# Two-layer transformer trunk with sparse attention, gated linear attention and expert layers

A Trainium2 kernel in Tile, and a series of changes to it. Each change is traced through the code, then its result is given.

The kernel runs two layers over 512 tokens: a mixer (sparse attention, then gated linear attention), an output projection with norm and routing, and 32 experts taken in eight groups of four. Large fp32 buffers are blocks of a hand-managed arena of 45184 columns per partition. `Block.v` places one tensor per dtype on a block's bytes, and small tiles come from rotating pools. The operands of `mm3` are split into F32R `hi` and `lo` parts and multiplied in three products. In `moe`, `gather` fills `xe` for one group, `expert_hidden` reads it, and the rows are scattered to `Y` or combined in place. The scheduler orders the engines from the recorded reads and writes of the same bytes.

## The inputs

The reference program's inputs, by name, type and shape:

~~~text
x: float32 [1, 512, 1024]
mem: float32 [1, 256, 1024]
positions: int32 [1, 512]
dsa_w_in: float32 [1, 1024, 3144]
dsa_idx_k_g: float32 [1, 64]
dsa_idx_k_b: float32 [1, 64]
gla_w_in: float32 [1, 1024, 2576]
gla_w_gate: float32 [1, 16, 384]
gla_b_gate: float32 [1, 384]
gla_norm_g: float32 [1, 192]
w_mem_kv: float32 [2, 1024, 512]
w_out: float32 [2, 1024, 1024]
ln1_g: float32 [2, 1024]
ln1_b: float32 [2, 1024]
ln2_g: float32 [2, 1024]
ln2_b: float32 [2, 1024]
moe_w_group: float32 [2, 1024, 4]
moe_b_group: float32 [2, 4]
moe_w_router: float32 [2, 4, 1024, 8]
moe_b_router: float32 [2, 4, 8]
moe_w13: float32 [2, 4, 8, 1024, 512]
moe_w2: float32 [2, 4, 8, 256, 1024]
~~~

## The kernel

This version passes the check below. Parts that the changes do not touch are left out, as marked.

~~~python
import itertools
import math
from contextlib import ExitStack, contextmanager, nullcontext
import numpy as np
import concourse.bass as bass
import concourse.tile as tile
from concourse import mybir
from concourse._compat import with_exitstack
F32 = mybir.dt.float32
F32R = mybir.dt.float32r
BF16 = mybir.dt.bfloat16
I32 = mybir.dt.int32
AF = mybir.ActivationFunctionType
OP = mybir.AluOpType
AX = mybir.AxisListType
P = 128
S = 512
NT = S // P
D = 1024
KD = D // P
HD = 64
DSA_H = 12
IDX_H = 8
TOPK = 128
NMEM = 256
MEM_H = 4
GH, GDK, GDV, GR = 4, 96, 192, 16
GATE_TAU = 16.0
NE = 32
FF = 256
CAP = 64
QE = 4
NBLK = S // CAP - 1
MAXBLK = 16
OVF_AT = (2, 0)
LIST_AT = (0, 0)
LAG = 2
LAGS = ((5, 5, 4, 4), (3, 2, 2, 2))
UNG = 1
IBUF = 2
KVC = 6
IS = ((6, 0, 0), (7, 0, 0), (5, 1, 0), (0, 1, 0), (0, 0, 1), (0, 0, 2))
KV1A = 1
PL = (0, 0, 0, 0, 0, 0)
RP = ()
SP = ()
CORD = 1
CPIN = 0
FILL = 1
FPIN = 0
LNP = ((2, 2, 2, 2), (2, 2, 2, 2))
ADDE = (0, 1, 0, 1)
YPE = (1, 1, 1, 1)
MIX0 = 2
KV_AT = (4, 1)
PRI = (0, 0, 0, 0)
LEAST = 512
PKEEP = (1024, 1024)
INPL = (0, 1)
OPS = 1
OAHEAD = 0
PK0 = ()
KEEP = {}
ALPHA = 4.0 ** 0.25
LN_EPS = 1e-5
RMS_EPS = 1e-6
NEG = -1.0e30
TAKEN = -3.0e38
TAKEN_T = -2.0e38
PAD = 3.0e38
C_QI, C_KI, C_WI, C_QM = 2304, 2816, 2880, 2888
TWO_PI = 2.0 * math.pi
ARENA = 44 * 1024 + 128
CONST_COLS = {}
# ... lines 75 to 104 left out
CONSTS = _const_pack()
class Block:
    def __init__(self, arena, off, n):
        self.arena, self.off, self.n, self.aps = arena, off, n, {}
    def v(self, *shape, dt=F32, parts=P, at=0):
        n = math.prod(shape)
        if dt not in self.aps:
            self.aps[dt] = self.arena.place(self.off, self.n, dt)
        ap = self.aps[dt][:parts, at:at + n]
        if len(shape) > 1:
            names = "abcd"[:len(shape)]
            ap = ap.rearrange(f"p ({' '.join(names)}) -> p {' '.join(names)}",
                              **{c: k for c, k in zip(names[:-1], shape[:-1])})
        return ap
    def free(self):
        self.arena.put(self)
class Arena:
    UNIT = 32
    def __init__(self, nc, n):
        self.nc, self.count, self.now = nc, 0, 0
        self.base = -(-nc.sbuf_base // 32) * 32
        nc.alloc_sbuf_tensor("arena", [P, n + 8], F32)
        self.age = np.zeros(n // self.UNIT, np.int64)
        self.used = np.zeros(n // self.UNIT, bool)
    def place(self, off, n, dt):
        self.count += 1
        return self.nc.alloc_sbuf_tensor_at(f"blk{self.count}", [P, n], dt, offset=self.base + 4 * off).ap()
    def get(self, n, low=False):
        u = -(-n // self.UNIT)
        best = None
        edge = np.flatnonzero(np.diff(np.concatenate(([True], self.used, [True])).astype(int)))
        for lo, hi in zip(edge[::2], edge[1::2]):
            for i in sorted({*range(lo, hi - u + 1, u), *range(hi - u, lo - 1, -u)}):
                k = (0 if low else int(self.age[i:i + u].max()), int(i))
                if best is None or k < best:
                    best = k
        if best is None:
            raise MemoryError(f"{n} of {self.room()} free")
        i = best[1]
        self.used[i:i + u] = True
        return Block(self, i * self.UNIT, u * self.UNIT)
    def many(self, count, n, low=False):
        try:
            a = self.get(count * n, low)
# ... lines 149 to 153 left out
    def room(self):
        return int((~self.used).sum()) * self.UNIT
    def put(self, b, old=False):
        self.now += not old
        i, u = b.off // self.UNIT, b.n // self.UNIT
# ... lines 159 to 163 left out
    def __init__(self, arena, n, count):
        self.blocks = arena.many(count, n)
# ... lines 166 to 168 left out
    def free(self, n=None):
        for _ in range(n or len(self.blocks)):
            self.blocks.pop(0).free()
class Mix:
    SK = 6
    def __init__(self, arena):
        self.arena, self.tiles, self.cols = arena, None, {}
# ... lines 176 to 187 left out
    def at(self, k, i):
        if k < self.SK:
            return tuple(self.tiles[i][j].v(P, dt=F32R, at=k * P) for j in range(2))
        return tuple(b.v(P, dt=F32R, at=i * P) for b in self.cols[k])
def run(steps, n=None):
    r = None
    for r in itertools.islice(steps, n):
        pass
    return r
class Trunk:
    def __init__(self, ctx, tc, ins, out, dbg=None, stop=None):
        self.ctx, self.tc, self.nc = ctx, tc, tc.nc
        self.ins, self.out, self.dbg, self.stop = ins, out, dbg or {}, stop
    def dump(self, name, ap):
        if name in self.dbg:
            self.nc.sync.dma_start(self.dbg[name], ap)
    def pools(self):
        tc, ctx = self.tc, self.ctx
        e = ctx.enter_context
        self.const = e(tc.tile_pool(name="const", bufs=1))
        self.ar = Arena(self.nc, ARENA)
        self.pp = e(tc.tile_pool(name="pp", bufs=1))
        self.sm = e(tc.tile_pool(name="sm", bufs=3))
        self.ps = e(tc.tile_pool(name="ps", bufs=1, space=bass.MemoryType.PSUM))
        self.dram = e(tc.tile_pool(name="dram", bufs=1, space=bass.MemoryType.DRAM))
    @contextmanager
    def phase(self, name):
        with self.tc.tile_pool(name=name, bufs=2, reuse_waits="tile") as p:
            self.wk = p
            yield
    @contextmanager
    def in_order(self):
        bb = self.nc.cur_bb
        ins = bb.bb.instructions
        last = ins[-1]
        yield
        assert self.nc.cur_bb is bb
        start = next(k for k in reversed(range(len(ins))) if ins[k] is last) + 1
        prev = {}
        for i in ins[start:]:
            if i.engine in prev:
                self.tc.add_manual_dep(i, prev[i.engine].name, mybir.DependencyInfo(
                    mybir.DependencyClass.NoSync, mybir.DependencyReason.DATA), reason="in_order")
            prev[i.engine] = i
    def mm(self, shape, dt=F32):
        return self.ps.tile(shape, dt, name="mm", tag="mm", bufs=2)
    def sc(self, shape, dt=F32):
        return self.ps.tile(shape, dt, name="sc", tag="sc", bufs=2)
    def tr(self, shape, dt=F32):
        return self.ps.tile(shape, dt, name="tr", tag="tr", bufs=2)
    def pv(self, shape, dt=F32):
        return self.ps.tile(shape, dt, name="pv", tag="pv", bufs=2)
    def c(self, name):
        o, n = CONST_COLS[name]
        return self.cpack[:, o:o + n]
    def split(self, raw, hi, lo, eng=None):
        self.nc.scalar.activation(hi, raw, AF.Copy)
        (eng or self.nc.vector).tensor_sub(lo, raw, hi.bitcast(F32))
    def split_piece(self, view, n, q, kp=2, to=None):
        if not to and self.place in INPL:
            return self.split_later(view, n, q, kp)()
        raw = self.ar.get(kp * n)
        self.nc.sync.dma_start(raw.v(kp, n), view[:, kp * q:kp * (q + 1), :])
        hi, lo = to or (self.ar.get(kp * n), self.ar.get(kp * n))
        self.split(raw.v(kp * n), hi.v(kp * n, dt=F32R), lo.v(kp * n, dt=F32R))
        raw.free()
        return hi, lo, n, kp
    def split_later(self, view, n, q, kp):
        raw = self.ar.get(kp * n)
        self.nc.sync.dma_start(raw.v(kp, n), view[:, kp * q:kp * (q + 1), :])
        def rest():
            hi = self.ar.get(kp * n)
            self.split(raw.v(kp * n), hi.v(kp * n, dt=F32R), raw.v(kp * n, dt=F32R))
            return hi, raw, n, kp
        return rest
    def split_pieces(self, view, n, kp=2):
        return [self.split_piece(view, n, q, kp) for q in range(KD // kp)]
    def piece(self, pieces, k, c0=0, c1=None):
        hi, lo, n, kp = pieces[k // pieces[0][3]]
        at = (k % kp) * n + c0
        w = (n if c1 is None else c1) - c0
        return hi.v(w, dt=F32R, at=at), lo.v(w, dt=F32R, at=at)
    def free_pieces(self, pieces):
        for hi, lo, _, _ in pieces:
            hi.free()
            lo.free()
    def mm3(self, ps, a, b):
        for k in range(KD):
            ah, al = a(k)
            bh, bl = b(k)
            self.nc.tensor.matmul(ps, ah, bh, start=(k == 0), stop=False)
            self.nc.tensor.matmul(ps, ah, bl, start=False, stop=False)
            self.nc.tensor.matmul(ps, al, bh, start=False, stop=(k == KD - 1))
    def load_consts(self):
        nc = self.nc
        self.cpack = self.const.tile([P, CONSTS.shape[1]], F32, name="cpack")
        nc.sync.dma_start(self.cpack, self.ins["consts"])
        self.ident = self.c("ident")
        self.ones_b = self.const.tile([P, P], BF16, name="ones_b")
        nc.gpsimd.memset(self.ones_b, 1.0)
        self.before_b = self.const.tile([P, P], BF16, name="before_b")
        nc.vector.tensor_copy(self.before_b, self.c("before"))
        self.masks = self.const.tile([P, 6, 32], I32, name="masks")
        nc.vector.tensor_copy(self.masks.rearrange("p a b -> p (a b)"), self.c("masks"))
        self.eps = self.const.tile([P, 2], F32, name="eps")
        nc.gpsimd.memset(self.eps[:, 0:1], LN_EPS)
        nc.gpsimd.memset(self.eps[:, 1:2], RMS_EPS)
    def bcast_row(self, src, dst, eng=None):
        n = dst.shape[-1]
        ap = bass.AP(tensor=src.tensor, offset=src.offset, ap=[[0, P], [1, n]])
        return (eng or self.nc.scalar).dma_start(dst, ap)
    NORMS = ("ln1_g", "ln1_b", "ln2_g", "ln2_b")
    def load_norms(self, layer):
        self.rows = self.ar.get(D, low=True)
        for j, n in enumerate(self.NORMS):
            self.nc.sync.dma_start(self.rows.v(D)[32 * j:32 * j + 1], self.ins[n][layer][None, :])
    def spread_norm(self, name, dst):
        j = 32 * self.NORMS.index(name)
        self.nc.gpsimd.partition_broadcast(dst, self.rows.v(D)[j:j + 1])
    def rope_tables(self):
        nc = self.nc
        n = NT * 32
        pi = self.pp.tile([P, NT], I32, name="pos_i")
        nc.sync.dma_start(pi, self.ins["pos"])
        pf = self.pp.tile([P, NT], F32, name="pos_f")
        nc.vector.tensor_copy(pf, pi)
# ... lines 314 to 345 left out
    def rope(self, src, nh, i):
        nc = self.nc
        if nh > 1:
            raw = self.wk.tile([P, nh * HD], F32, name="rope0", tag="rope0")
# ... lines 350 to 352 left out
        t1 = self.wk.tile([P, nh * HD], F32, name="rope1", tag="rope1", bufs=4)
        t2 = self.wk.tile([P, nh * HD], F32, name="rope2", tag="rope2", bufs=1)
# ... lines 355 to 363 left out
    def transposes(self, srcs):
        t = self.tr([P, 4, P])
        for j, s in enumerate(srcs):
            self.nc.tensor.transpose(t[:s.shape[-1], j, :], s, self.ident)
        return t
    def copy_act(self, dst, src):
        self.nc.scalar.activation(dst, src, AF.Copy)
    def mem_kv(self, layer):
        wv = self.ins["w_mem_kv"][layer].rearrange("(k p) c -> p k c", p=P)
        m = self.split_pieces(self.ins["memT"], NMEM, kp=4)
        kv = self.ar.get(4 * NMEM, low=True)
        kmT, vm = kv.v(2, NMEM), kv.v(2, NMEM, at=2 * NMEM)
        for half, dst in enumerate((kmT, vm)):
            w = self.split_pieces(wv[:, :, half * 256:(half + 1) * 256], 256)
            a, b = (m, w) if half else (w, m)
            for j in range(2):
                ps = self.mm([P, 512])
                self.mm3(ps[:, :NMEM], lambda k: self.piece(a, k, j * P, (j + 1) * P), lambda k: self.piece(b, k))
                self.copy_act(dst[:, j, :], ps[:, :NMEM])
                if j:
                    self.free_pieces(w)
                    if half:
                        self.free_pieces(m)
                yield kv, kmT, vm
    def softmax_rows(self, s_ap, n, bias, pr, pool=False):
        nc = self.nc
        mx = self.sm.tile([P, 1], F32, name="mx")
        nm = self.sm.tile([P, 1], F32, name="nm")
        sm = self.sm.tile([P, 1], F32, name="smx")
        if bias is not None:
            src = self.wk.tile([P, 512], F32, name="smask", tag="smask")
# ... lines 395 to 402 left out
        rs = self.sm.tile([P, 1], F32, name="rs")
# ... lines 404 to 480 left out
    def indexer(self, qiT, kiT, wi, bias, acc_b):
# ... lines 482 to 485 left out
        for i in range(1, NT):
            n = (i + 1) * P
            acc = acc_b.v(n, at=(0, 0, 2, 5)[i] * P)
            for h in range(IDX_H):
# ... lines 490 to 495 left out
                else:
                    t = self.wk.tile([P, 512], F32, name="sct", tag="smask")
# ... lines 498 to 504 left out
            for _ in range(TOPK // 8):
                m8 = self.sm.tile([P, 8], F32, name="m8")
# ... lines 507 to 517 left out
    def dsa_layer(self, Y):
# ... lines 519 to 535 left out
        wi = self.pp.tile([P, NT, IDX_H], F32, name="wi")
        def got_qi(half):
            def f(i, ps):
                r = self.rope(ps, 4, i)
                def fin():
                    t = self.transposes([r[:, j * P:(j + 1) * P] for j in range(2)])
                    self.copy_act(qiT[:, 2 * half:2 * half + 2, i * P:(i + 1) * P], t[:, 0:2, :])
                return fin
            return f
        qms, kds = Ring(ar, 256, 4), Ring(ar, P, 4)
        def got_misc(i, ps):
            st = self.sm.tile([P, 6], F32, name="kst")
            mv = self.sm.tile([P, 2], F32, name="kmv")
            nc.vector.bn_stats(st, ps[:, 0:HD])
            nc.vector.bn_aggr(mv, st)
            rstd = self.sm.tile([P, 1], F32, name="krs")
            nc.scalar.activation(rstd, mv[:, 1:2], AF.Sqrt, bias=self.eps[:, 0:1])
            nc.vector.reciprocal(rstd, rstd)
            kn = self.wk.tile([P, HD], F32, name="kn")
# ... lines 555 to 579 left out
            def f(i, ps):
                r = self.rope(ps, 6, i)
                def fin():
                    t = self.transposes([r[:, j * P:(j + 1) * P] for j in range(3)])
                    self.copy_act(dst[:, 3 * half:3 * half + 3, i * P:(i + 1) * P], t[:, 0:3, :])
                return fin
            return f
        def got_v(half):
            def f(i, ps):
                self.copy_act(v[:, i, half * 384:(half + 1) * 384], ps)
# ... lines 590 to 603 left out
            def f():
                run(choice, c)
                run(memory, m)
                if e:
                    run(choice)
                    run(early, e)
# ... lines 610 to 640 left out
    def load_router(self, layer):
        nc = self.nc
        self.gT = gT = self.pp.tile([P, 2, KD], F32, name="gT")
        nc.sync.dma_start(gT, self.ins["ln1T"][layer])
        wr = self.pp.tile([P, KD, 36], F32, name="wr")
        nc.sync.dma_start(wr, self.ins["wr"][layer])
        br = self.pp.tile([P, 36], F32, name="br")
# ... lines 648 to 655 left out
    def post_mixer(self, layer, mix, xsrc, mixer):
        nc, ar, wk = self.nc, self.ar, self.wk
        wr, br = self.router
        lg = self.routing_start()
        wv = self.ins["w_out"][layer].rearrange("(k p) c -> p k c", p=P)
        xb = ar.many(NT, D)
        for i in range(NT):
            nc.sync.dma_start(xb[i].v(D), xsrc[:, i, :])
        N = 256
        st = wk.tile([P, NT, D // N, 6], F32, name="lst", bufs=1)
        def project(c, i, w):
            ps = self.mm([P, 512])
            self.mm3(ps[:, :N], lambda k: mix.at(k, i),
                     lambda k: self.piece(w, k))
            xa = xb[i].v(N, at=c * N)
            nc.vector.scalar_tensor_tensor(xa, xa, ALPHA, ps[:, :N], op0=OP.mult, op1=OP.add)
            nc.vector.bn_stats(st[:, i, c, :], xa)
        def norm(i):
            x = xb[i].v(D)
            mv = self.sm.tile([P, 2], F32, name="lmv")
            nc.vector.bn_aggr(mv, st[:, i])
            rstd = self.sm.tile([P, 1], F32, name="lrs")
# ... lines 678 to 681 left out
        def turn(i):
            x = xb[i].v(D)
            xT = xTs[i] = wk.tile([P, KD, P], F32, name="x1T", bufs=2)
            for h in range(2):
                t = self.transposes([x[:, (4 * h + j) * P:(4 * h + j + 1) * P] for j in range(4)])
                if h or i < NT - 1:
                    self.copy_act(xT[:, 4 * h:4 * h + 4, :], t)
                else:
                    nc.vector.tensor_copy(xT[:, 0:4, :], t)
        def logits(i):
            x, xT = xb[i].v(D), xTs[i]
            ps = self.pv([P, 512])
            for k in range(KD):
                nc.tensor.matmul(ps[:, :36], xT[:, k, :], wr[:, k, :], start=(k == 0), stop=(k == KD - 1))
            nc.vector.tensor_add(lg[:, i, 7:43], ps[:, :36], br)
            self.copy_act(hi[i], x)
            nc.gpsimd.tensor_sub(lo[i], x, hi[i].bitcast(F32))
        NC = D // N
        raw = {}
        def load(*cs):
            for c in cs:
                raw[c] = [self.split_later(wv[:, :, c * N:(c + 1) * N], N, q, 4) for q in range(2)]
        def split(c):
            ws[c] = [f() for f in raw[c]]
        ws = {}
        load(0, 1)
        split(0)
        split(1)
        done = 0
        if mixer:
# ... lines 712 to 719 left out
            load(3)
            split(2)
            self.free_pieces(ws[1])
            split(3)
            done = 2
        else:
            load(2)
        self.prefetch(layer, *PK0)
        for c in range(done, NC):
            w = ws[c]
            if c < NC - 1:
                for i in range(NT):
                    project(c, i, w)
                self.free_pieces(w)
                if not done and c + 2 < NC:
                    split(c + 2)
                    if c + 3 < NC:
                        load(c + 3)
                    self.prefetch(layer, *PKEEP)
                continue
            hb, hi, lo = [], [], [b.v(D, dt=F32R) for b in xb]
            self.prefetch(layer)
            with self.in_order():
                for i in range(NT + 3):
                    if i < NT:
                        project(c, i, w)
                        norm(i)
                        for b in mix.tiles[i]:
                            b.free()
                        hb.append(ar.get(D))
                        hi.append(hb[i].v(D, dt=F32R))
                        self.prefetch(layer, *([D] * (i < NT - 1)))
                    if 0 < i <= NT:
# ... lines 753 to 763 left out
    def routing_start(self):
        nc, pp = self.nc, self.pp
        self.lg = pp.tile([P, NT, 43], F32, name="lg")
        self.em = pp.tile([P, NT, 38], F32, name="em")
        nc.gpsimd.memset(self.lg[:, :, 0:7], PAD)
        nc.gpsimd.memset(self.em[:, :, 0:6], PAD)
        self.top = pp.tile([P, NT, 2, 8], F32, name="top")
        self.Mb = pp.tile([P, NT, NE], BF16, name="Mb")
        self.slm = pp.tile([P, NT, NE], F32, name="slm")
        self.cnt = pp.tile([P, NE], F32, name="cnt")
        return self.lg
    def choose(self, i):
        nc, sm = self.nc, self.sm
        lg, em, g8, e8 = self.lg[:, i], self.em[:, i], self.top[:, i, 0], self.top[:, i, 1]
        gr = sm.tile([P, 11], F32, name="gr")
        er = sm.tile([P, 38], F32, name="er")
        gn = sm.tile([P, 4], F32, name="gn")
# ... lines 781 to 799 left out
    def routing_rows(self):
# ... lines 801 to 804 left out
        ge = sm.tile([P, NT, 4], F32, name="gexp", bufs=1)
        nc.vector.tensor_sub(ge, self.lg[:, :, 7:11], wide(gm, 4))
        nc.scalar.activation(ge, ge, AF.Exp)
        pg = sm.tile([P, NT], F32, name="pg_", bufs=1)
        nc.vector.tensor_reduce(pg, ge, AX.X, OP.add)
        nc.vector.reciprocal(pg, pg)
        ed = sm.tile([P, NT], F32, name="ed", bufs=1)
        nc.vector.tensor_sub(ed, v1[:, :, 0], v0[:, :, 0])
        nc.scalar.activation(ed, ed, AF.Exp)
        dn = sm.tile([P, NT], F32, name="dn", bufs=1)
        nc.vector.tensor_scalar(dn, ed, 1.0, None, op0=OP.add)
        nc.vector.reciprocal(dn, dn)
        wt = sm.tile([P, 2, NT], F32, name="wt", bufs=1)
        nc.vector.tensor_mul(wt[:, 0, :], pg, dn)
        nc.vector.tensor_mul(wt[:, 1, :], wt[:, 0, :], ed)
        E0 = wk.tile([P, NT, NE], F32, name="E0", bufs=1)
        E1 = wk.tile([P, NT, NE], F32, name="E1", bufs=1)
        t = wk.tile([P, NT, NE], F32, name="vt", bufs=1)
        first = sm.tile([P, NT], F32, name="first", bufs=1)
# ... lines 824 to 828 left out
        self.V = V = pp.tile([P, NT, NE, 3], F32R, name="V")
# ... lines 830 to 836 left out
    def overflow_list(self):
        nc, pp = self.nc, self.pp
        tmp = self.wk.tile([P, D], F32, name="ys", tag="ys")
        act = tmp[:, 0:NE * NBLK].rearrange("p (e j) -> p e j", e=NE)
        nc.vector.tensor_tensor(act, self.cnt[:, :, None].to_broadcast([P, NE, NBLK]),
                                self.c("blk64")[:, None, :].to_broadcast([P, NE, NBLK]), OP.is_gt)
        af = act.rearrange("p e j -> p (e j)")
        n = self.sm.tile([P, 1], F32, name="novf")
        nc.vector.tensor_reduce(n, af, AX.X, OP.add)
        self.novf = pp.tile([P, 1], I32, name="novi")
        nc.vector.tensor_copy(self.novf, n)
        nc.vector.tensor_mul(af, af, self.c("blk"))
        top = tmp[:, 224:224 + MAXBLK]
        for r in range(MAXBLK // 8):
            nc.vector.max(top[:, r * 8:(r + 1) * 8], af)
            nc.vector.match_replace(af, top[:, r * 8:(r + 1) * 8], af, -1.0)
        b = tmp[:, 240:240 + MAXBLK]
        nc.vector.tensor_scalar(b, top, -1.0, 1000.0, op0=OP.mult, op1=OP.add)
        nc.vector.tensor_scalar(b, b, float(NE * NBLK - 1), None, op0=OP.min)
        ge = tmp[:, 512:512 + MAXBLK * NE].rearrange("p (b e) -> p b e", b=MAXBLK)
        nc.vector.tensor_tensor(ge, b[:, :, None].to_broadcast([P, MAXBLK, NE]),
                                self.c("blk0")[:, None, :].to_broadcast([P, MAXBLK, NE]), OP.is_ge)
        ex = tmp[:, 256:256 + MAXBLK]
        nc.vector.tensor_reduce(ex, ge, AX.X, OP.add)
        nc.vector.tensor_scalar(ex, ex, -1.0, None, op0=OP.add)
        self.ovf_e = pp.tile([P, MAXBLK], I32, name="ovfe")
        nc.vector.tensor_copy(self.ovf_e, ex)
        off = tmp[:, 272:272 + MAXBLK]
        nc.vector.scalar_tensor_tensor(off, ex, -float(NBLK), b, op0=OP.mult, op1=OP.add)
        nc.vector.tensor_scalar(off, off, float(CAP), float(CAP), op0=OP.mult, op1=OP.add)
        pm = tmp[:, 512:512 + 3 * NT * NE].rearrange("p (e a i) -> p e a i", e=NE, a=3)
        nc.vector.tensor_copy(pm[:, :, 0, :], self.slm.rearrange("p i e -> p e i"))
        nc.vector.tensor_copy(pm[:, :, 1, :], self.V[:, :, :, 0].bitcast(F32).rearrange("p i e -> p e i"))
        nc.vector.tensor_add(pm[:, :, 2, :], *(self.V[:, :, :, j].bitcast(F32).rearrange("p i e -> p e i") for j in (1, 2)))
        self.ovf_pm = self.dram.tile([NE, P, 3 * NT], F32, name="ovf_pm")
        self.ovf_off = self.dram.tile([1, MAXBLK], F32, name="ovf_off")
        nc.gpsimd.dma_start(self.ovf_pm.rearrange("e p i -> p e i"), pm.rearrange("p e a i -> p e (a i)"))
        nc.gpsimd.dma_start(self.ovf_off, off[0:1, :])
# ... lines 875 to 885 left out
    def prefetch(self, layer, *keep):
        try:
            held = [self.ar.get(n) for n in keep]
        except MemoryError:
            return
        self.load_experts(layer)
        for b in held:
            self.ar.put(b, old=True)
# ... lines 894 to 915 left out
    def expert_hidden(self, xe, e4, w13):
# ... lines 917 to 923 left out
        sa = wk.tile([P, P], F32, name="sa")
# ... lines 925 to 927 left out
        aT = wk.tile([P, P], F32, name="aT", bufs=3)
        nc.vector.tensor_copy(aT, t[:, 0, :])
        return aT
    def gather(self, q, hi, lo, meanwhile=()):
        nc, wk = self.nc, self.wk
        W = QE * CAP
        oh = wk.tile([P, NT, W], F32R, name="oh", bufs=1)
# ... lines 935 to 950 left out
        for k2 in range(KD // 2):
            if k2 not in pss:
                pss[k2] = self.mm([P, 2, W])
            ps = pss[k2]
            if q or k2 > 1:
                products(2 * k2)
                products(2 * k2 + 1)
# ... lines 958 to 964 left out
            for kk in range(2):
                k = 2 * k2 + kk
                g, b = self.gT[:, 0, k:k + 1], self.gT[:, 1, k:k + 1]
                if kk:
                    nc.scalar.activation(xe[k], ps[:, kk, :], AF.Identity, bias=b, scale=g)
                else:
                    nc.vector.tensor_scalar(xe[k], ps[:, kk, :], g, b, op0=OP.mult, op1=OP.add)
        pi = self.pv([P, QE // 2, 2, 3])
        for j in range(QE // 2):
# ... lines 974 to 977 left out
        val = self.sm.tile([P, QE // 2, 3], F32, name="val")
        for s in range(2):
            nc.vector.tensor_copy(val[s * CAP:(s + 1) * CAP], pi[s * CAP:(s + 1) * CAP, :, s, :])
        wt = self.sm.tile([P, QE // 2], F32, name="wts")
        nc.vector.tensor_add(wt, val[:, :, 1], val[:, :, 2])
        tmp = self.sm.tile([P, QE // 2], F32, name="slt")
        if q < NE // QE - UNG:
            nc.vector.tensor_scalar(tmp, val[:, :, 0], 0.5, 8192.0, op0=OP.is_lt, op1=OP.mult)
            idx = self.sm.tile([P, QE // 2], I32, name="idx")
            nc.vector.scalar_tensor_tensor(idx, val[:, :, 0], -1.0, tmp, op0=OP.add, op1=OP.add)
            return xe, wt, idx
        nc.vector.tensor_scalar(tmp, val[:, :, 0], S + 0.5, -float(S), op0=OP.is_gt, op1=OP.mult)
        nc.vector.tensor_add(tmp, tmp, val[:, :, 0])
        return xe, wt, tmp
    def moe(self, layer, hi, lo, hb, xb, Y, done):
        nc, wk, ar = self.nc, self.wk, self.ar
        NQ = NE // QE
        scat = []
        got, spread = self.gather(0, hi, lo, (self.routing_rows,)), []
        for q in range(NQ):
            xe, wt, idx = got
            for j in range(QE // 2):
                aTs, ws = [], []
                if j == 1 and q + 1 < NQ:
                    got = self.gather(q + 1, hi, lo)
                if (q, j) == KV_AT and not layer and not KV1A:
                    self.kv = run(self.mem_kv(1))
                if (q, j) == LIST_AT:
                    self.overflow_list()
                if q == NQ - 1 and j == 0:
                    self.xe.free(2)
                late = j == 1 and q + 2 == NQ
                self.prefetch(layer, *([D, D] if late else KEEP.get((q, j), ())))
                if late:
                    self.residual(layer, hb, xb)
                last = q == NQ - 1 and j == QE // 2 - 1
                fill = self.read_back(Y, hb) if last else None
                with self.in_order() if last and FPIN else nullcontext():
                    for s in range(2):
                        e4 = 2 * j + s
                        w = self.loaded.pop((layer, q * QE + e4))
                        aTs.append(self.expert_hidden(xe, e4, w[1].__getitem__))
                        ws.append(w)
                        for blk in w[0][0]:
                            blk.free()
                        if last and FILL == 0:
                            fill(2 * s)
                            fill(2 * s + 1)
                    if last and FILL == 1:
                        for i in range(NT):
                            fill(i)
                if last:
                    self.xe.free()
                local = q >= NQ - UNG
                if local:
                    yb = (ar.get(D), ar.get(D))
                    yh, yl = (b.v(D, dt=F32R) for b in yb)
                else:
                    ys = wk.tile([P, D], F32, name="ys", tag="ys")
# ... lines 1037 to 1052 left out
                if local:
# ... lines 1054 to 1056 left out
                    spread.append((oh, yh, yl, (ohb, *yb)))
                    if q == NQ - 2 and j == 0:
                        continue
                    self.combine(layer, hb, spread, done if last else None)
                    for _, _, _, bs in spread:
                        for b in bs:
# ... lines 1063 to 1065 left out
                if (q, j) == OVF_AT:
                    self.overflow(layer, hi, lo, Y)
                st = nc.gpsimd.indirect_dma_start(
                    out=Y, out_offset=bass.IndirectOffsetOnAxis(ap=idx[:, j:j + 1], axis=0),
                    in_=ys, in_offset=None, bounds_check=2 * S - 1, oob_is_err=False)
                for s in scat:
                    self.tc.declare_no_dep(st.ins, s.ins, reason="rows of other slots")
                scat.append(st)
    def overflow(self, layer, hi, lo, Y):
# ... lines 1075 to 1078 left out
        with tc.For_i(0, count, 1) as n:
            e = nc.values_load(self.ovf_e[0:1, bass.ds(n, 1)], engines=[mybir.EngineType.SP], min_val=0, max_val=NE - 1)
            pm = wk.tile([P, 3, NT], F32, name="opm", bufs=1)
            off = wk.tile([P, 1], F32, name="oof", bufs=1)
# ... lines 1083 to 1102 left out
            val = wk.tile([CAP, 2], F32, name="oval", bufs=1)
            nc.vector.tensor_copy(val, pi[:CAP, 0:2])
            big = wk.tile([CAP, 1], F32, name="obig", bufs=1)
            nc.vector.tensor_scalar(big, val[:, 0:1], 0.5, 8192.0, op0=OP.is_lt, op1=OP.mult)
            idx = wk.tile([CAP, 1], I32, name="oidx", bufs=1)
            nc.vector.scalar_tensor_tensor(idx, val[:, 0:1], -1.0, big, op0=OP.add, op1=OP.add)
            ys = wk.tile([P, D], F32, name="ys", tag="ys")
# ... lines 1110 to 1119 left out
        for blk in (*bs, ob):
            blk.free()
    def residual(self, layer, hb, xb):
        nc, ar = self.nc, self.ar
        gb = ar.get(D), ar.get(D)
        g, b = gb[0].v(D), gb[1].v(D)
        self.spread_norm("ln1_g", g)
        self.spread_norm("ln1_b", b)
        nc.gpsimd.tensor_scalar(b, b, ALPHA, None, op0=OP.mult)
        for i in range(NT):
            x = hb[i].v(D)
            nc.vector.tensor_add(x, hb[i].v(D, dt=F32R).bitcast(F32), xb[i].v(D, dt=F32R).bitcast(F32))
            nc.vector.scalar_tensor_tensor(x, x, ALPHA, g, op0=OP.mult, op1=OP.mult)
            nc.gpsimd.tensor_add(x, x, b)
        for blk in (*gb, *xb):
            blk.free()
    def read_back(self, Y, hb):
        nc, ar = self.nc, self.ar
        yv = Y.rearrange("(r i p) f -> p r i f", r=2, p=P)
        yb = [ar.get(2 * D) for _ in range(NT)]
        for i in range(NT):
            nc.sync.dma_start(yb[i].v(2, D), yv[:, :, i, :])
        def add(i):
            x, y = hb[i].v(D), yb[i].v(2, D)
            h = D // 2
            for r in range(2 - YPE[i]):
                if ADDE[i] < 2:
                    (nc.vector, nc.gpsimd)[ADDE[i]].tensor_add(x, x, y[:, r, :])
                else:
                    cut = (640, 768)[ADDE[i] - 2]
                    nc.vector.tensor_add(x[:, :cut], x[:, :cut], y[:, r, :cut])
                    nc.gpsimd.tensor_add(x[:, cut:], x[:, cut:], y[:, r, cut:])
            if not YPE[i]:
                yb[i].free()
        self.yb = yb
        return add
    def combine(self, layer, hb, spread, done):
# ... lines 1157 to 1165 left out
        def add(i):
            x = hb[i].v(D)
            s = sm.tile([P, 2], F32, name="csum")
# ... lines 1169 to 1181 left out
            if done:
                nm = sm.tile([P, 1], F32, name="cmean")
                nc.vector.tensor_scalar(nm, s[:, 0:1], s[:, 1:2], -1.0 / D, op0=OP.add, op1=OP.mult)
                sq = sm.tile([P, 1], F32, name="csq")
# ... lines 1186 to 1194 left out
        def scale(i):
# ... lines 1196 to 1202 left out
            done(i, x)
        if not done:
            for i in range(NT):
                add(i)
# ... lines 1207 to 1241 left out
        else:
            body()
        for blk in (*hb, gb, sqb):
            blk.free()
    def gla_x(self):
        nc = self.nc
        xT = [(self.ar.get(4 * S), self.ar.get(4 * S), S, 4) for _ in range(2)]
        def fill(i, x2):
            for h in range(2):
                t = self.transposes([x2[:, (4 * h + j) * P:(4 * h + j + 1) * P] for j in range(4)])
                hi, lo = (b.v(4, S, dt=F32R)[:, :, i * P:(i + 1) * P] for b in xT[h][:2])
                self.copy_act(hi, t)
                nc.vector.tensor_sub(lo, t, hi.bitcast(F32))
        return xT, fill
    def gla_layer(self, x, kv, Y):
        nc, ar, wk = self.nc, self.ar, self.wk
        kv_b, kmT, vm = kv
        wv = self.ins["gla_w_in"][0].rearrange("(k p) c -> p k c", p=P)
        GW = GH * GDK
        wg = wk.tile([GR + 1, GW], F32, name="wg", bufs=1)
        nc.scalar.dma_start(wg, self.ins["wg"])
        ng = wk.tile([P, GDV], F32, name="ng", bufs=1)
        self.bcast_row(self.ins["gla_norm_g"], ng)
        qmT_b = ar.get(2 * S, low=True)
        qmT = qmT_b.v(2, S)
        a1T_b = ar.get(S)
# ... lines 1268 to 1272 left out
        def got_misc(i, ps):
            a1 = wk.tile([P, GR + 1], F32, name="a1", bufs=3)
            nc.gpsimd.memset(a1[:, GR:GR + 1], 1.0)
            nc.vector.tensor_copy(a1[:, 0:GR], ps[:, 0:GR])
            qm = wk.tile([P, 256], F32, name="qm", bufs=3)
            self.copy_act(qm, ps[:, GR:GR + 256])
            def gate():
                z = self.pv([P, 512])
                nc.tensor.matmul(z[:, :GW], a1T[:, i * P:(i + 1) * P], wg, start=True, stop=True)
                nc.vector.tensor_scalar(gt[:, i, :], z[:, :GW], 0.0, None, op0=OP.min)
                nc.vector.scalar_tensor_tensor(az[:, i, :], gt[:, i, :], 2.0, z[:, :GW], op0=OP.mult, op1=OP.subtract)
            def fin():
                t = self.transposes([qm[:, 0:P], qm[:, P:2 * P], a1])
                self.copy_act(qmT[:, :, i * P:(i + 1) * P], t[:, 0:2, :])
                nc.vector.tensor_copy(a1T[:, i * P:(i + 1) * P], t[:GR + 1, 2, :])
                self.later.insert(1, gate)
            return fin
        self.in_proj(wv, 2304, GR + 256, x, got_misc)
        self.finish()
        nc.scalar.activation(az, az, AF.Exp)
# ... lines 1293 to 1295 left out
        a1T_b.free()
        kT_b, qT_b, bT_b = (ar.get(GH * S, low=True) for _ in range(3))
        kT, qT, bT = (b.v(GH, S, parts=GDK) for b in (kT_b, qT_b, bT_b))
        def got_qk(dst, scale):
            def f(i, ps):
                r = wk.tile([P, GW], F32, name="qk_s", tag="qk_s", bufs=3)
                nc.scalar.activation(r, ps, AF.Copy, scale=scale)
                def fin():
                    t = self.transposes([r[:, h * GDK:(h + 1) * GDK] for h in range(GH)])
                    nc.vector.tensor_copy(dst[:, :, i * P:(i + 1) * P], t[:GDK])
                return fin
            return f
# ... lines 1308 to 1331 left out
            def f(i, ps):
                self.copy_act(v[:, i, half * 384:(half + 1) * 384], ps)
            return f
        def got_r(half):
            def f(i, ps):
                d = sr[:, i, half * 384:(half + 1) * 384]
                nc.scalar.activation(d, ps, AF.Silu)
                d3 = d.rearrange("p (h d) -> p h d", h=2)
                nc.gpsimd.tensor_mul(d3, d3, ng[:, None, :].to_broadcast([P, 2, GDV]))
# ... lines 1341 to 1356 left out
        el = wk.tile([GDK, GH * NT], F32, name="el", bufs=1)
# ... lines 1358 to 1361 left out
        def states():
            for i in range(NT - 1):
                t = self.tr([P, GH, P])
                kd = wk.tile([P, GH, GDK], F32, name="kdt", tag="qk_s", bufs=3)
# ... lines 1366 to 1368 left out
                for a in range(2):
                    d = self.pv([P, 2, GDV])
                    for hh in range(2):
# ... lines 1372 to 1376 left out
                        else:
                            nc.vector.scalar_tensor_tensor(st[i + 1][:, h, :], st[i][:, h, :],
                                                           el[:, h * NT + i:h * NT + i + 1], d[:GDK, hh, :],
                                                           op0=OP.mult, op1=OP.add)
                yield
        steps = states()
        self.in_proj(wv, 1920, 384, x, got_r(1), lambda: run(steps, 1))
        run(steps)
        kl_b.free()
# ... lines 1386 to 1390 left out
    def gla_out(self, mix, atT, v, qb, st, sr, blocks):
# ... lines 1392 to 1394 left out
        def gated(i, a):
            if not a:
                ogs[i] = wk.tile([P, 768], F32, name="og")
            og = ogs[i]
            o = (self.pv if (i + OPS) % 2 else self.sc)([P, 2, GDV])
            for hh in range(2):
                h = 2 * a + hh
                if i:
                    nc.tensor.matmul(o[:, hh, :], qb[:, h, i * P:(i + 1) * P], st[i][:, h, :], start=True, stop=False)
                nc.tensor.matmul(o[:, hh, :], atT[:, h, i, :], v[:, i, h * GDV:(h + 1) * GDV],
                                 start=(i == 0), stop=True)
            ss = self.sm.tile([P, 2], F32, name="ss")
            sq = wk.tile([P, GDV], F32, name="sq", bufs=1)
            for hh in range(2):
                nc.scalar.activation(sq, o[:, hh, :], AF.Square, accum_out=ss[:, hh:hh + 1])
            nc.scalar.activation(ss, ss, AF.Sqrt, bias=self.eps[:, 1:2], scale=1.0 / GDV)
            nc.vector.reciprocal(ss, ss)
            for hh in range(2):
                h = 2 * a + hh
                nc.vector.scalar_tensor_tensor(og[:, h * GDV:(h + 1) * GDV], o[:, hh, :], ss[:, hh:hh + 1],
                                               sr[:, i, h * GDV:(h + 1) * GDV], op0=OP.mult, op1=OP.mult)
        def turned(i):
            og = ogs[i]
            for g0, n in ((0, 4), (4, 2)):
                t = self.transposes([og[:, (g0 + j) * P:(g0 + j + 1) * P] for j in range(n)])
                for j in range(n):
                    h, l = mix.at(g0 + j, i)
                    self.copy_act(h, t[:, j, :])
                    nc.vector.tensor_sub(l, t[:, j, :], h.bitcast(F32))
        for i in range(NT + OAHEAD):
            if i < NT:
                gated(i, 0)
                gated(i, 1)
            if i >= OAHEAD:
                turned(i - OAHEAD)
                yield
        for b in blocks:
            b.free()
    def gla_intra(self, kT, qT, bT, atT):
        nc, ar = self.nc, self.ar
        nc.gpsimd.memset(atT, 0.0)
        ad_b = ar.get(GH * NT * 32)
# ... lines 1437 to 1453 left out
        def products(li, B, kk, qq):
            if B == 64:
                pps = [self.sc([64, 2, NT, 64]) for _ in range(2)]
                for h in range(GH):
                    for i in range(NT):
                        nc.tensor.matmul(pps[h // 2][:, h % 2, i, :], kk[:, h, i * P:i * P + 64],
                                         qq[:, h, i * P + 64:(i + 1) * P], start=True, stop=True)
                for a, pp in enumerate(pps):
                    nc.vector.tensor_copy(atT[0:64, 2 * a:2 * a + 2, :, 64:128], pp)
            elif B == 32:
                ps = self.sc([P, GH, NT, 32])
                for h in range(GH):
                    for i in range(NT):
                        for c in (0, 2):
                            o = i * P + c * 32
                            nc.tensor.matmul(ps[c * 32:(c + 1) * 32, h, i, :], kk[:, h, o:o + 32],
                                             qq[:, h, o + 32:o + 64], start=True, stop=True)
                for c in (0, 2):
                    nc.vector.tensor_copy(atT[c * 32:(c + 1) * 32, :, :, (c + 1) * 32:(c + 2) * 32],
                                          ps[c * 32:(c + 1) * 32])
            else:
                ps = self.sc([P, GH, NT, 32])
                for h in range(GH):
                    for i in range(NT):
                        for c in range(4):
                            o = i * P + c * 32
                            nc.tensor.matmul(ps[c * 32:(c + 1) * 32, h, i, :], kk[:, h, o:o + 32],
                                             qq[:, h, o:o + 32], start=True, stop=True)
                nc.vector.copy_predicated(ad, self.masks[:, li - 2, None, :].to_broadcast([P, GH * NT, 32]),
                                          ps.rearrange("p h i b -> p (h i) b"))
        waiting = []
        for li, B in enumerate(sizes):
            f = factors(li, B) if B else None
            waiting.append((li, B, kT if f is None else f, qT if f is None else f))
            if len(waiting) == IBUF:
                products(*waiting.pop(0))
            yield
        for w in waiting:
            products(*w)
            yield
        for b in room:
            b.free()
        for c in range(4):
            self.copy_act(atT[c * 32:(c + 1) * 32, :, :, c * 32:(c + 1) * 32].rearrange("p h i b -> p (h i) b"),
                          ad[c * 32:(c + 1) * 32])
        ad_b.free()
        self.dump("atT", atT)
    def run(self):
        nc = self.nc
        self.pools()
        self.nload, self.loaded = [0, 0], {}
        self.later, self.part = [], None
        xsrc = self.ins["x"].rearrange("(i p) d -> p i d", p=P)
        x2d = self.dram.tile([S, D], F32, name="x2d")
        Y = [self.dram.tile([2 * S, D], F32, name="Y", tag=f"Y{layer}") for layer in range(2)]
        self.place = 0
        with self.phase("dsa"):
            mix, mixer = self.dsa_layer(Y[0])
        for layer in range(2):
            with self.phase(f"post{layer}"):
                xb, hb, hi, lo = self.post_mixer(layer, mix, xsrc, mixer)
                self.xe = Ring(self.ar, D, 4)
                self.load_norms(layer)
                self.prefetch(layer)
            if self.stop == f"route{layer}":
                return
            with self.phase(f"moe{layer}"):
                if layer:
                    def done(i, x):
                        nc.scalar.dma_start(self.out[i * P:(i + 1) * P, :], x)
                else:
                    def done(i, x):
                        if not i:
                            self.next = self.gla_x()
                        self.next[1](i, x)
                        nc.scalar.dma_start(x2d[i * P:(i + 1) * P, :], x)
                self.moe(layer, hi, lo, hb, xb, Y[layer], done)
            if self.stop == f"x2_{layer}":
                return
            if layer == 0:
                self.place = 1
                with self.phase("gla"):
                    mix, mixer = self.gla_layer(self.next[0], self.kv, Y[1])
                xsrc = x2d.rearrange("(i p) d -> p i d", p=P)
@with_exitstack
def trunk_kernel(ctx: ExitStack, tc: tile.TileContext, ins, out, dbg=None, stop=None):
    Trunk(ctx, tc, ins, out, dbg, stop).run()
def layout(inp):
# ... lines 1542 to 1544 left out
    r = {
        "x": f(x),
        "xT": f(x.T.reshape(KD, P, S).transpose(1, 0, 2)),
        "memT": f(mem.T.reshape(KD, P, NMEM).transpose(1, 0, 2)),
        "pos": f(g["positions"][0].reshape(NT, P).T),
# ... lines 1550 to 1563 left out
def build(nc, arrays, dbg_shapes=None, stop=None):
    ins = {n: nc.dram_tensor("in_" + n, a.shape, mybir.dt.from_np(a.dtype), kind="ExternalInput").ap()
           for n, a in arrays.items()}
    out = nc.dram_tensor("out_0_dram", (S, D), F32, kind="ExternalOutput").ap()
    dbg = {n: nc.dram_tensor("dbg_" + n, s, F32, kind="ExternalOutput").ap() for n, s in (dbg_shapes or {}).items()}
# ... lines 1569 to 1579 left out
~~~

## The check

Each version is built for the chip and then run in the instruction-level simulator with its race detector on. The run must end, and the outputs must be finite and agree with the reference within bounds. A version can fail by a data race (a PSUM bank conflict among them), a semaphore race, a deadlock, NaN or inf, wrong values, a read of memory that it has not written, or a refusal by the build. The simulator fills memory that was never written with NaN and refuses most reads of bytes that still belong to an earlier tile. Tile gives a tile its slot at its first write; tiles of one tag take their slots in the order in which the code first writes them, while other ready work may be reordered; a deadlock over slots is found when the kernel is built.

## Change 1, to the kernel above

~~~diff
--- before.py
+++ after.py
@@ -998,18 +998,14 @@
             xe, wt, idx = got
             for j in range(QE // 2):
                 aTs, ws = [], []
-                if j == 1 and q + 1 < NQ:
-                    got = self.gather(q + 1, hi, lo)
                 if (q, j) == KV_AT and not layer and not KV1A:
                     self.kv = run(self.mem_kv(1))
                 if (q, j) == LIST_AT:
                     self.overflow_list()
-                if q == NQ - 1 and j == 0:
-                    self.xe.free(2)
                 late = j == 1 and q + 2 == NQ
+                if (q, j) == (NQ - 3, 1):
+                    self.load_norms(layer)
                 self.prefetch(layer, *([D, D] if late else KEEP.get((q, j), ())))
-                if late:
-                    self.residual(layer, hb, xb)
                 last = q == NQ - 1 and j == QE // 2 - 1
                 fill = self.read_back(Y, hb) if last else None
                 with self.in_order() if last and FPIN else nullcontext():
@@ -1026,6 +1022,10 @@
                     if last and FILL == 1:
                         for i in range(NT):
                             fill(i)
+                if j == 1 and q + 1 < NQ:
+                    got = self.gather(q + 1, hi, lo)
+                if late:
+                    self.residual(layer, hb, xb)
                 if last:
                     self.xe.free()
                 local = q >= NQ - UNG
@@ -1512,8 +1512,7 @@
         for layer in range(2):
             with self.phase(f"post{layer}"):
                 xb, hb, hi, lo = self.post_mixer(layer, mix, xsrc, mixer)
-                self.xe = Ring(self.ar, D, 4)
-                self.load_norms(layer)
+                self.xe = Ring(self.ar, D, 2)
                 self.prefetch(layer)
             if self.stop == f"route{layer}":
                 return
~~~

The change issues the next `gather` and `residual` after both `expert_hidden` calls, shrinks `self.xe` from four blocks to two, and calls `load_norms` late inside `moe`. Two things are to be checked: whether every `expert_hidden` read of `xe` for `q` is issued before `gather(q + 1, hi, lo)` rewrites those blocks, and whether `load_norms` finds `D` free in the arena and fills `self.rows` before `residual` reads it.

`gather` writes `xe[k]` for 8 chunks of `W = QE * CAP` = 256 columns, 2048 in all, which is the two blocks of 1024 in `self.xe`. `expert_hidden(xe, e4, w[1].__getitem__)` reads them with `e4 = 2 * j + s`: 0 and 1 at `j == 0`, 2 and 3 at `j == 1`. The line `got = self.gather(q + 1, hi, lo)` now stands below that `for s in range(2):` loop. All four reads are recorded before the rewrite, and a write waits for earlier recorded reads of its bytes. The last gather, of group 7, likewise reads `hi` and `lo` before `residual` overwrites `hb` and frees `xb`.

`NQ - 3` is 5, and `late` holds at (6, 1). In (5, 0), after that step's `prefetch`, two experts return their `w[0][0]` blocks; the `w13` of one, two `D` by `FF` matrices by its name, is 4096 columns in fp32. `load_norms` takes its 1024 columns before the `prefetch` of (5, 1) can use them. Its four row DMAs are recorded two steps before `spread_norm` reads `self.rows`.

Verdict: it passes the check.

Result: the version passed the check.

## Change 2, on top of change 1

~~~diff
--- before.py
+++ after.py
@@ -243,23 +243,14 @@
     def split(self, raw, hi, lo, eng=None):
         self.nc.scalar.activation(hi, raw, AF.Copy)
         (eng or self.nc.vector).tensor_sub(lo, raw, hi.bitcast(F32))
-    def split_piece(self, view, n, q, kp=2, to=None):
-        if not to and self.place in INPL:
-            return self.split_later(view, n, q, kp)()
-        raw = self.ar.get(kp * n)
-        self.nc.sync.dma_start(raw.v(kp, n), view[:, kp * q:kp * (q + 1), :])
-        hi, lo = to or (self.ar.get(kp * n), self.ar.get(kp * n))
-        self.split(raw.v(kp * n), hi.v(kp * n, dt=F32R), lo.v(kp * n, dt=F32R))
-        raw.free()
-        return hi, lo, n, kp
-    def split_later(self, view, n, q, kp):
-        raw = self.ar.get(kp * n)
-        self.nc.sync.dma_start(raw.v(kp, n), view[:, kp * q:kp * (q + 1), :])
+    def split_piece(self, view, n, q, kp=2, to=None, wait=False):
+        lo = to[1] if to else self.ar.get(kp * n)
+        self.nc.sync.dma_start(lo.v(kp, n), view[:, kp * q:kp * (q + 1), :])
         def rest():
-            hi = self.ar.get(kp * n)
-            self.split(raw.v(kp * n), hi.v(kp * n, dt=F32R), raw.v(kp * n, dt=F32R))
-            return hi, raw, n, kp
-        return rest
+            hi = to[0] if to else self.ar.get(kp * n)
+            self.split(lo.v(kp * n), hi.v(kp * n, dt=F32R), lo.v(kp * n, dt=F32R))
+            return hi, lo, n, kp
+        return rest if wait else rest()
     def split_pieces(self, view, n, kp=2):
         return [self.split_piece(view, n, q, kp) for q in range(KD // kp)]
     def piece(self, pieces, k, c0=0, c1=None):
@@ -700,7 +691,7 @@
         raw = {}
         def load(*cs):
             for c in cs:
-                raw[c] = [self.split_later(wv[:, :, c * N:(c + 1) * N], N, q, 4) for q in range(2)]
+                raw[c] = [self.split_piece(wv[:, :, c * N:(c + 1) * N], N, q, kp=4, wait=True) for q in range(2)]
         def split(c):
             ws[c] = [f() for f in raw[c]]
         ws = {}
~~~

The change merges `split_later` into `split_piece` with a `wait` flag, and loads the raw data straight into `lo` when `to` is given as well. Two things are to be checked: whether the DMA into `to[1]` waits for all reads of any piece held there before, and whether `self.split` takes `hi` from the raw values before `tensor_sub` overwrites them in `lo`.

With `to` given, the version it starts from wrote `to[1]` by `tensor_sub` inside the call; now `dma_start` writes it first. Any matmuls on a piece held there must be recorded before the call, since that version overwrote it in the call too, and the scheduler makes a DMA wait for recorded reads of its bytes just as a compute write does. The F32 view written and the F32R view read lie at one offset, as `raw` in `split_later` already did. Without `to`, `self.place` is 0 or 1, both in `INPL`, so the old path was `split_later`: one `get`, the DMA, a second `get`. The new path keeps that order, and `wait=True` hands back `rest` for `load`.

In `split`, `scalar.activation` reads the raw values in `lo` and writes `hi`. `tensor_sub` needs `hi`, so it waits for that activation, and its write to `lo` comes after the activation's read. Each element is written where it was read. The Trainium skill, page "VectorE: DVE Perf Modes", gives `tensor_tensor` no two-port mode, so no second half runs ahead of its reads.

Verdict: it passes the check.

Result: the version passed the check.

## Change 3, on top of change 1

~~~diff
--- before.py
+++ after.py
@@ -1024,8 +1024,6 @@
                             fill(i)
                 if j == 1 and q + 1 < NQ:
                     got = self.gather(q + 1, hi, lo)
-                if late:
-                    self.residual(layer, hb, xb)
                 if last:
                     self.xe.free()
                 local = q >= NQ - UNG
~~~

The change removes the call of `residual` from `moe`, leaving the method itself in place. Two things are to be checked: whether `hb` holds the full sum of `hi` and `lo`, scaled by `ALPHA` and the `ln1` rows, when `combine` adds to it, and whether the blocks of `xb` return to the arena before `read_back` and later `ar.get` calls need the room.

In `post_mixer` each `hb[i]` is written only as `hi[i]`, its `dt=F32R` view, by `self.copy_act(hi[i], x)`. `Block.v` places a separate tensor per dtype, so `hb[i].v(D)` is another tensor on the same bytes. Its first writer was `residual`, which put in `hi` plus `lo`, times `ALPHA` and `ln1_g`, plus the scaled `ln1_b`. That call is gone. At (7, 0) `local` is true, and `combine` runs `add(i)` on `x = hb[i].v(D)`; at (7, 1) `read_back` does `tensor_add(x, x, y[:, r, :])`. The first of these reads an F32 tensor that nothing wrote, on bytes that still belong to the F32R tensor of `hi`, and the simulator refuses the read.

`xb` keeps 4096 of 45184 columns. At (7, 1) two experts remain, in fp32 3 * `D` * `FF` / `P` = 6144 columns each, so by the sum of columns the 8192 of `read_back` still fit. A second fault is behind the refusal: a chip would return `hi` alone, without `lo`, `ALPHA` or the rows, and give wrong values. The read comes before any output is compared.

Verdict: it reads memory that it has not written, or goes out of bounds.

Result: the version read memory that it had not written, or went out of bounds.

~~~text
RuntimeError: Attempt to read data for sbuf tensor blk424_6580 (id: 1076) accessed memory that's potentially conflicting with
  - blk274_4052 (line 131, id: 769)
~~~

## Change 4, to the kernel above

~~~diff
--- before.py
+++ after.py
@@ -1421,13 +1421,7 @@
                     h, l = mix.at(g0 + j, i)
                     self.copy_act(h, t[:, j, :])
                     nc.vector.tensor_sub(l, t[:, j, :], h.bitcast(F32))
-        for i in range(NT + OAHEAD):
-            if i < NT:
-                gated(i, 0)
-                gated(i, 1)
-            if i >= OAHEAD:
-                turned(i - OAHEAD)
-                yield
+            yield
         for b in blocks:
             b.free()
     def gla_intra(self, kT, qT, bT, atT):
~~~

The change deletes the loop over `i` in `gla_out` that called `gated` and `turned`, and places a `yield` at the end of `turned`. Two things are to be checked: whether `gated` and `turned` still execute for every `i`, so that the `mix.at` tiles are written before `project` reads them, and whether `blocks` are freed only after the last matmul reading them is issued.

`gated` and `turned` are local functions of `gla_out`, and the deleted loop held their only calls. The new `yield` is indented into `turned`, which makes that function a generator, and `gla_out` itself has no `yield` left. Calling `gla_out` therefore runs to its end at once, and neither `self.copy_act(h, t[:, j, :])` nor the `tensor_sub` into `l` is ever issued. Those lines write `mix.at(g0 + j, i)` for the six chunks 0 to 5, the ones that `at` takes from `self.tiles` since `SK = 6`.

`blocks` are freed in that call, but every matmul of `gated` on `atT`, `v`, `qb` and `st` has gone too, so no reader there loses its data.

In `post_mixer` of the second layer, `project` calls `mm3` with `lambda k: mix.at(k, i)`, and its first matmul takes `ah` from chunk 0. That F32R tensor was never written. The arena has served the whole first layer and this mixer, so its bytes still belong to an earlier block, and the read is refused. On a chip the projection would multiply leftover data.

Verdict: it reads memory that it has not written, or goes out of bounds.

Result: the version read memory that it had not written, or went out of bounds.

~~~text
RuntimeError: Attempt to read data for sbuf tensor blk578_8844 (id: 1346) accessed memory that's potentially conflicting with
  - blk544_8742 (line 131, id: 1302)
~~~
